# Two-layer trunk with convolution, attention, bidirectional SSD and squared-ReLU MLP branches

A Trainium2 kernel in Tile, and a series of changes to it. Each change is traced through the code, then its result is given.

The kernel runs two layers over 256 tokens, with x held transposed in SBUF as eight 128-row slabs. Weights stream in through `Stream.load`, are split into a high and a low F32R part, and each `product` adds three matmuls per slab into a PSUM bank that ScalarE and VectorE empty. TensorE is under `manual_schedule`, so its instructions keep the order in which the code traces them, while the other engines' ready work may be reordered. Attention, SSD and norm work sits in Python generators that `Slots` resumes at `tick()`, two ticks per `product`, so their matmuls fall between the weight matmuls. PSUM serves five tags (`mm`, `pt`, `fb`, `oy`, `s`), SBUF scratch comes from tags such as `t2` and `b8`, and Tile gives the waits for dependencies on tiles and slots.

## The inputs

The reference program's inputs, by name, type and shape:

~~~text
x: float32 [1, 256, 1024]
positions: int32 [1, 256]
mix_norm_w: float32 [2, 1024]
w_in: float32 [2, 1024, 14400]
conv_a_w: float32 [2, 3, 1024]
w_a_out: float32 [2, 1024, 1024]
w_b_out: float32 [2, 1024, 1024]
ssd_conv_w: float32 [2, 5, 3072]
ssd_conv_b: float32 [2, 3072]
ssd_a_log: float32 [2, 2, 32]
ssd_dt_bias: float32 [2, 2, 32]
ssd_d: float32 [2, 32]
ssd_norm_w: float32 [2, 2048]
w_c_out: float32 [2, 2048, 1024]
w_o: float32 [2, 1024, 1024]
mlp_norm_w: float32 [2, 1024]
w_ff1: float32 [2, 1024, 4096]
w_ff2: float32 [2, 4096, 1024]
final_norm_w: float32 [1024]
~~~

## The kernel

This version passes the check below.

~~~python
import heapq
import math
from contextlib import ExitStack
import numpy as np
import concourse.bass as bass
import concourse.tile as tile
from concourse import mybir
from concourse._compat import with_exitstack
F32 = mybir.dt.float32
F32R = mybir.dt.float32r
I32 = mybir.dt.int32
AF = mybir.ActivationFunctionType
ALU = mybir.AluOpType
PSUM = bass.MemoryType.PSUM
P = 128
D = 1024
S = 256
DEPTH = 2
KT = 8
HEADS = 16
FF = 4 * D
EPS = 1e-6
C_MIXW, C_MLPW, C_CONVA, C_SCW, C_SCB, C_SNW, C_SD, C_DTB, C_ALOG, C_SGN = (
    0, 8, 16, 40, 160, 184, 200, 216, 217, 218)
NSMALL = 219
K_ID, K_CNT, K_TRI, K_MSK, K_SEL, K_INVF, K_ROT, K_ROTC, K_RSGN = (
    0, 128, 640, 1152, 1408, 1472, 1473, 1474, 1475)
NCONST = 1476
SWAP = [j + 8 if j < 8 else j - 8 if j < 16 else j for j in range(32)]
TWO_PI = 2.0 * math.pi
PRIO_W = 300
T2 = 5
ATT_DELAY = 5
SSD_EVERY = 3
Y_DELAY = 6
SSD_RESUME = 5
SSD_START = 4
GN_DELAY = 9, 9
GN_DELAY2 = 6, 5
MASK_PE = (0,)
def _bits(v, n):
    m, e = math.frexp(v)
    return math.ldexp(round(m * 2.0**n), e - n)
PI_1 = _bits(TWO_PI, 11)
PI_2 = _bits(TWO_PI - PI_1, 11)
PI_3 = TWO_PI - PI_1 - PI_2
class Slots:
    def __init__(self):
        self.now, self.seq, self.heap = 0, 0, []
    def launch(self, job, delay=0):
        heapq.heappush(self.heap, (self.now + delay, self.seq, job))
        self.seq += 1
    def tick(self):
        self.now += 1
        while self.heap and self.heap[0][0] <= self.now:
            _, seq, job = heapq.heappop(self.heap)
            d = next(job, None)
            if d is not None:
                heapq.heappush(self.heap, (self.now + max(d, 1), seq, job))
    def until(self, done):
        while not done():
            assert self.heap
            self.tick()
@with_exitstack
def trunk_kernel(ctx: ExitStack, tc: tile.TileContext, xT, pos, wst, wdt, small, fin, consts, out):
    nc = tc.nc
    PE, ACT, DVE, POOL = nc.tensor, nc.scalar, nc.vector, nc.gpsimd
    cpool = ctx.enter_context(tc.tile_pool(name="cpool", bufs=1))
    b8 = ctx.enter_context(tc.tile_pool(name="b8", bufs=10))
    wraw = ctx.enter_context(tc.tile_pool(name="wraw", bufs=5))
    wspl = ctx.enter_context(tc.tile_pool(name="wspl", bufs=3))
    tmp = ctx.enter_context(tc.tile_pool(name="tmp", bufs=1))
    psp = ctx.enter_context(tc.tile_pool(name="psp", bufs=1, space=PSUM))
    ctx.enter_context(tc.manual_schedule(engines={mybir.EngineType.PE}))
    x = cpool.tile([P, KT, S], F32, name="x")
    cst = cpool.tile([P, NCONST], F32, name="cst")
    sm = [cpool.tile([P, NSMALL], F32, name=f"sm{l}") for l in range(DEPTH)]
    finw = cpool.tile([P, KT], F32, name="finw")
    posi = cpool.tile([P, S], I32, name="posi")
    FIRST = 10**6
    with tc.high_priority(offset=FIRST):
        nc.scalar.dma_start(sm[0], small[0])
    for c2, rank in enumerate((0, 2, 4, 5)):
        with tc.high_priority(offset=FIRST - 10000 * rank):
            nc.sync.dma_start(x[:, 2 * c2 : 2 * c2 + 2, :], xT[:, 2 * c2 : 2 * c2 + 2, :])
    with tc.high_priority(offset=FIRST - 60000):
        nc.sync.dma_start(cst, consts)
    nc.gpsimd.dma_start(posi, pos.to_broadcast([P, S]))
    nc.gpsimd.dma_start(sm[1], small[1])
    nc.gpsimd.dma_start(finw, fin)
    ident = cst[:, K_ID : K_ID + 128]
    cntm = cst[:, K_CNT : K_CNT + 512].rearrange("p (q k) -> p q k", q=2)
    tri = cst[:, K_TRI : K_TRI + 512].rearrange("p (j l) -> p j l", j=4)
    ones = cpool.tile([P, 2], F32, name="ones")
    POOL.memset(ones, 1.0)
    epsc = cpool.tile([P, 1], F32, name="epsc")
    POOL.memset(epsc, EPS)
    sel = cpool.tile([P, 64], F32R, name="sel")
    identr = cpool.tile([P, P], F32R, name="identr")
    mskr = cpool.tile([P, 4, P], F32R, name="mskr")
    cosT = cpool.tile([P, S], F32, name="cosT")
    sinT = cpool.tile([P, S], F32, name="sinT")
    def constants():
        ACT.copy(sel, cst[:, K_SEL : K_SEL + 64])
        ACT.copy(identr, ident)
        for j in range(4):
            ACT.copy(mskr[:, j, :], cst[:, K_MSK + 128 * (j // 2) : K_MSK + 128 * (j // 2) + 128])
    def bank(tag, bufs):
        return psp.tile([P, 512], F32, name=tag, tag=tag, bufs=bufs)
    def mmbank():
        return bank("mm", 3)
    def big(name, dt=F32R):
        return b8.tile([P, 8, 256], dt, name=name, tag="b8")
    def t2k(name):
        return tmp.tile([P, 2, 256], F32, name=name, tag="t2", bufs=T2)
    def halves(ps):
        return ps.rearrange("p (h s) -> p h s", h=2)
    slots = Slots()
    tick = slots.tick
    class Stream:
        def __init__(self, l):
            self.l, self.i = l, 0
        def load(self, src):
            rank = {(0, 1): 1, (0, 2): 3}.get((self.l, self.i))
            with tc.high_priority(offset=FIRST - 10000 * rank if rank else PRIO_W):
                raw = wraw.tile([P, 1024], F32, name="raw")
                nc.sync.dma_start(raw, src)
            with tc.high_priority(offset=PRIO_W):
                wh = wspl.tile([P, 1024], F32R, name="wh")
                wl = wspl.tile([P, 1024], F32R, name="wl")
                n = 512 if rank else 1024
                for i in range(0, 1024, n):
                    split_to(wh[:, i : i + n], wl[:, i : i + n], raw[:, i : i + n])
            return wh, wl
        def next(self):
            p, h = divmod(self.i, 2)
            self.i += 1
            return self.load(wst[self.l, p][:, h * 1024 : h * 1024 + 1024])
    def split_to(dst_h, dst_l, src):
        ACT.copy(dst_h, src)
        DVE.tensor_tensor(dst_l, src, dst_h.bitcast(F32), ALU.subtract)
    def product(ps, w, r, first=True, last=True):
        wh, wl = (t.rearrange("p (k c) -> p k c", k=8) for t in w)
        rh, rl = r
        for kt in range(8):
            PE.matmul(ps, wh[:, kt, :], rh[:, kt, :], start=first and kt == 0, stop=False)
            PE.matmul(ps, wh[:, kt, :], rl[:, kt, :], start=False, stop=False)
            PE.matmul(ps, wl[:, kt, :], rh[:, kt, :], start=False, stop=last and kt == 7)
            if kt % 4 == 3:
                tick()
    def chunks(st, n, r, kbs=None):
        ps = mmbank()
        for h in range(n):
            if kbs is None:
                product(ps[:, h * 256 : h * 256 + 256], st.next(), r)
            else:
                for kb in range(kbs):
                    product(ps[:, h * 256 : h * 256 + 256], st.next(), r[kb], kb == 0, kb == kbs - 1)
        return halves(ps)[:, 0:n, :]
    GROUPS = [(0, 2), (2, 2), (4, 2), (6, 1), (7, 1)]
    class Squares:
        def __init__(self):
            self.acc = tmp.tile([P, 2, 256], F32, name="sqa", bufs=2)
            self.n = 0
            self.late = []
        def add(self, c, late=False):
            n = c.shape[1]
            if late:
                sq = t2k("sq")
                ACT.activation(sq[:, 0, :], c[:, 0, :], AF.Square)
                self.late.append(sq[:, 0, :])
                return
            if self.n == 0:
                assert n == 2
                ACT.activation(self.acc, c, AF.Square)
            else:
                sq = t2k("sq")
                ACT.activation(sq[:, 0:n, :], c, AF.Square)
                a = self.acc[:, 0:n, :]
                DVE.tensor_tensor(a, a, sq[:, 0:n, :], ALU.add)
            self.n += n
        def mean(self, n, sqrt):
            parts = [self.acc[:, h, :] for h in range(2)] + self.late
            if not self.late:
                DVE.tensor_tensor(parts[0], parts[0], parts[1], ALU.add)
                parts = parts[:1]
            ps = bank("pt", 1)
            for i, a in enumerate(parts):
                for t in range(2):
                    PE.matmul(ps[:, t : t + 1], a[:, t * 128 : t * 128 + 128], ones[:, 0:1],
                              start=i == 0 and t == 0, stop=i == len(parts) - 1, skip_group_check=True)
            ms = tmp.tile([P, 2], F32, name="ms", bufs=2)
            rs = tmp.tile([P, 2], F32, name="rs", bufs=2)
            if sqrt:
                ACT.activation(ms, ps[:, 0:2], AF.Sqrt, bias=epsc, scale=1.0 / n)
            else:
                DVE.tensor_scalar(ms, ps[:, 0:2], 1.0 / n, EPS, ALU.mult, ALU.add)
            DVE.reciprocal(rs, ms)
            return rs
    def bcast_tokens(rs):
        ps = bank("pt", 1)
        for t in range(2):
            PE.matmul(ps[:, t * 128 : t * 128 + 128], rs[:, t : t + 1].to_broadcast([P, P]), ident,
                      start=True, stop=True)
        return ps[:, 0:256]
    def scaled_split(dst, kt, wcol):
        h, lo = dst
        ACT.activation(h[:, kt, :], x[:, kt, :], AF.Copy, scale=wcol)
        DVE.scalar_tensor_tensor(lo[:, kt, :], x[:, kt, :], wcol, h[:, kt, :].bitcast(F32),
                                 ALU.mult, ALU.subtract)
    def rotary_tables():
        pf = tmp.tile([P, S], F32, name="pf", tag="rt0")
        DVE.tensor_copy(pf, posi)
        ang = tmp.tile([P, S], F32, name="ang", tag="rt1")
        DVE.tensor_scalar(ang, pf, cst[:, K_INVF : K_INVF + 1], None, ALU.mult)
        MAG = 1.5 * 2.0**23
        k = tmp.tile([P, S], F32, name="rk", tag="rt2")
        DVE.tensor_scalar(k, ang, 1.0 / TWO_PI, MAG, ALU.mult, ALU.add)
        DVE.tensor_scalar(k, k, MAG, None, ALU.subtract)
        kh = tmp.tile([P, S], F32, name="rkh", tag="rt3")
        MAG2 = MAG * 4096.0
        DVE.tensor_scalar(kh, k, MAG2, None, ALU.add)
        DVE.tensor_scalar(kh, kh, MAG2, None, ALU.subtract)
        kl = tmp.tile([P, S], F32, name="rkl", tag="rt0")
        DVE.tensor_tensor(kl, k, kh, ALU.subtract)
        for kk, c in ((kh, PI_1), (kl, PI_1), (kh, PI_2), (kl, PI_2), (k, PI_3)):
            DVE.scalar_tensor_tensor(ang, kk, -c, ang, ALU.mult, ALU.add)
        lim = 3.1415925
        DVE.tensor_scalar(ang, ang, lim, -lim, ALU.min, ALU.max)
        sn = tmp.tile([P, S], F32, name="sn", tag="rt2")
        ACT.activation(sn, ang, AF.Sin)
        DVE.tensor_scalar(sinT, sn, cst[:, K_RSGN : K_RSGN + 1], None, ALU.mult)
        DVE.scalar_tensor_tensor(ang, ang, -1.0, ang, ALU.mult, ALU.max)
        DVE.tensor_scalar(ang, ang, -1.0, math.pi / 2, ALU.mult, ALU.add)
        cs = tmp.tile([P, S], F32, name="cs", tag="rt3")
        ACT.activation(cs, ang, AF.Sin)
        DVE.tensor_scalar(cosT, cs, cst[:, K_ROT : K_ROT + 1], cst[:, K_ROTC : K_ROTC + 1], ALU.mult, ALU.add)
    def layer(l, xw, squares):
        prm = sm[l]
        def col(c):
            return prm[:, c : c + 1]
        st = Stream(l)
        done = set()
        uh, ul = u = big("uh"), big("ul")
        norm = {}
        def norm_job():
            norm["rs"] = rs = squares.mean(D, True)
            yield 3
            pn = bcast_tokens(rs)
            for kt in range(KT):
                uf = tmp.tile([P, S], F32, name="uf", tag="cacc", bufs=2)
                DVE.scalar_tensor_tensor(uf, x[:, kt, :], col(C_MIXW + kt), pn, ALU.mult, ALU.mult)
                split_to(uh[:, kt, :], ul[:, kt, :], uf)
            if l == 0:
                constants()
                rotary_tables()
            done.add("u")
        slots.launch(norm_job(), 3)
        v = big("v", F32)
        vv = v.rearrange("p a b -> p (a b)").rearrange("p (t c) -> p t c", t=2)
        for c in range(4):
            ps = mmbank()
            ws = st.next(), st.next()
            for t in range(2):
                o_ = ps[:, t * 256 : t * 256 + 256]
                us = slice(t * 128, t * 128 + 128)
                for kb, w in enumerate(ws):
                    wh, wl = (t_.rearrange("p (k c) -> p k c", k=4) for t_ in w)
                    for k in range(4):
                        kt = 4 * kb + k
                        PE.matmul(o_, xw[0][:, kt, us], wh[:, k, :], start=kt == 0, stop=False)
                        PE.matmul(o_, xw[0][:, kt, us], wl[:, k, :], start=False, stop=False)
                        PE.matmul(o_, xw[1][:, kt, us], wh[:, k, :], start=False, stop=kt == 7)
                    tick()
            for t in range(2):
                ACT.activation(vv[:, t, c * 256 : c * 256 + 256], ps[:, t * 256 : t * 256 + 256], AF.Copy,
                               scale=norm["rs"][:, t : t + 1])
        assert "u" in done
        ssd = {}
        def dt_job(ps):
            r_ = tmp.tile([P, S], F32, name="dt_r", tag="rt0")
            DVE.tensor_scalar(r_, ps, col(C_DTB), None, ALU.add)
            ab = tmp.tile([P, S], F32, name="dt_ab", tag="rt1")
            DVE.scalar_tensor_tensor(ab, r_, -1.0, r_, ALU.mult, ALU.max)
            ex = tmp.tile([P, S], F32, name="dt_ex", tag="rt2")
            ACT.activation(ex, ab, AF.Exp, scale=-1.0)
            zero = tmp.tile([P, 1], F32, name="zero")
            dtcol = tmp.tile([P, 1], F32, name="dtcol")
            DVE.tensor_scalar(zero, ab[:, 0:1], 0.0, None, ALU.min)
            ACT.activation(dtcol, col(C_ALOG), AF.Exp, bias=zero)
            DVE.tensor_tensor(dtcol, dtcol, col(C_SGN), ALU.mult)
            DVE.tensor_scalar(ab, ex, 2.0, None, ALU.add)
            rc = tmp.tile([P, S], F32, name="dt_rc", tag="rt3")
            DVE.reciprocal(rc, ab)
            DVE.tensor_tensor(ex, ex, rc, ALU.mult)
            w_ = tmp.tile([P, S], F32, name="dt_w", tag="rt1")
            DVE.tensor_tensor(w_, ex, ex, ALU.mult)
            pl = tmp.tile([P, S], F32, name="dt_p", tag="rt3")
            DVE.tensor_scalar(pl, w_, 1.0 / 15.0, None, ALU.mult)
            for c in (13.0, 11.0, 9.0, 7.0, 5.0, 3.0):
                DVE.scalar_tensor_tensor(pl, pl, 1.0 / c, w_, ALU.add, ALU.mult)
            DVE.scalar_tensor_tensor(pl, pl, 1.0, ex, ALU.add, ALU.mult)
            DVE.tensor_scalar(r_, r_, 0.0, None, ALU.max)
            DVE.scalar_tensor_tensor(pl, pl, 2.0, r_, ALU.mult, ALU.add)
            DVE.tensor_scalar(pl, pl, dtcol, None, ALU.mult)
            yield 16
            tp = bank("pt", 1)
            for t in range(2):
                PE.transpose(tp[:, t * 128 : t * 128 + 128], pl[:, t * 128 : t * 128 + 128], ident)
            tpv = tp[:, 0:256].rearrange("p (t c) -> p t c", t=2)
            dtt = tmp.tile([P, 2, 128], F32, name="dtt", tag="rt2")
            DVE.tensor_scalar(dtt[:, :, 0:64], tpv[:, :, 0:64], 1.18e-38, None, ALU.max)
            DVE.tensor_copy(dtt[:, :, 64:128], tpv[:, :, 64:128])
            lnd = tmp.tile([P, 2, 64], F32, name="lnd")
            ACT.activation(lnd, dtt[:, :, 0:64], AF.Ln)
            yield 6
            pc = bank("pt", 1)
            pcv = pc[:, 0:128].rearrange("p (t c) -> p t c", t=2)
            for t in range(2):
                for d in range(2):
                    PE.matmul(pcv[:, t, d * 32 : d * 32 + 32], tri[:, 2 * d + t, :],
                              dtt[:, t, 64 + d * 32 : 96 + d * 32], start=True, stop=True)
            bs = tmp.tile([P, 2, 64], F32, name="bs")
            DVE.tensor_tensor(bs, lnd, pcv, ALU.subtract)
            chr_ = tmp.tile([P, 2, 64], F32R, name="chr")
            ACT.copy(chr_, pcv)
            cum2 = tmp.tile([P, 2, 128], F32, name="cum2", tag="rt1")
            DVE.tensor_copy(cum2[:, :, 0:64], chr_.bitcast(F32))
            DVE.tensor_tensor(cum2[:, :, 64:128], pcv, chr_.bitcast(F32), ALU.subtract)
            yield 10
            tp = bank("pt", 1)
            for t in range(2):
                PE.transpose(tp[:, t * 128 : t * 128 + 128], cum2[:, t, :], ident)
            chl = tmp.tile([P, S], F32R, name="chl")
            ACT.copy(chl, tp[:, 0:256])
            ssd["bs"], ssd["chl"] = bs, chl
        ps = mmbank()[:, 0:256]
        product(ps, st.load(wdt[l]), u)
        slots.launch(dt_job(ps))
        xs = [big(f"xs{i}", F32) for i in range(2)]
        def xsr(ct):
            return xs[ct // 8][:, ct % 8, :]
        def conv5(raw, wct):
            acc = tmp.tile([P, S], F32, name="cacc", bufs=2)
            wc = C_SCW + 5 * wct
            DVE.tensor_scalar(acc, raw, col(wc + 2), col(C_SCB + wct), ALU.mult, ALU.add)
            for j in (0, 1, 3, 4):
                lo, hi = max(0, 2 - j), min(S, S + 2 - j)
                DVE.scalar_tensor_tensor(acc[:, lo:hi], raw[:, lo + j - 2 : hi + j - 2], col(wc + j),
                                         acc[:, lo:hi], ALU.mult, ALU.add)
            ACT.activation(raw, acc, AF.Silu)
        def ssd_pair(g, hp, xt, cb, ar):
            bs, chl = ssd["bs"], ssd["chl"]
            ct = 4 * g + hp
            av = []
            for j in range(2):
                h = 2 * ct + j
                fb = bank("fb", 2)
                PE.matmul(fb[:, 0:256], sel[:, h : h + 1].to_broadcast([P, P]), chl, start=True, stop=True)
                PE.matmul(fb[:, 256:512], sel[:, 32 + h : 33 + h].to_broadcast([P, P]), chl,
                          start=False, stop=True, skip_group_check=True)
                a = ar[(2 * ct + j) % len(ar)]
                av.append(a)
                ACT.activation(a[:, 128:256], fb[:, 128:256], AF.Exp, bias=bs[:, 0, h : h + 1])
                ACT.activation(a[:, 256:384], fb[:, 256:384], AF.Exp, bias=bs[:, 1, 32 + h : 33 + h])
                lg = tmp.tile([P, 512], F32, name="lg", bufs=2)
                if j in MASK_PE:
                    yield 2
                    PE.matmul(fb, identr, mskr.rearrange("p j l -> p (j l)"), start=False, stop=True,
                              skip_group_check=True)
                for d in range(2):
                    for t in range(2):
                        q = slice((2 * d + t) * 128, (2 * d + t) * 128 + 128)
                        b = bs[:, t, 32 * d + h : 32 * d + h + 1]
                        if j in MASK_PE:
                            ACT.activation(lg[:, q], fb[:, q], AF.Exp, bias=b)
                        else:
                            DVE.scalar_tensor_tensor(lg[:, q], fb[:, q], b,
                                                     cst[:, K_MSK + 128 * d : K_MSK + 128 * d + 128],
                                                     ALU.add, ALU.add)
                if j not in MASK_PE:
                    ACT.activation(lg, lg, AF.Exp)
                DVE.tensor_tensor(a.rearrange("p (q l) -> p q l", q=4)[:, 0::3, :],
                                  lg[:, 0:256].rearrange("p (q l) -> p q l", q=2),
                                  lg[:, 256:512].rearrange("p (q l) -> p q l", q=2), ALU.add)
                DVE.tensor_tensor(a, a, cb, ALU.mult)
            yield Y_DELAY
            py = bank("oy", 1)
            for t in range(2):
                for j in range(2):
                    PE.matmul(py[j * 64 : j * 64 + 64, 0:256],
                              xt[:, t, hp * 128 + j * 64 : hp * 128 + j * 64 + 64],
                              av[j][:, t * 256 : t * 256 + 256], start=t == 0, stop=t == 1)
            xv = xsr(ct)
            DVE.scalar_tensor_tensor(xv, xv, col(C_SD + ct), py[:, 0:256], ALU.mult, ALU.add)
            done.add(("y", ct))
        def ssd_job():
            ar4 = big("ar", F32).rearrange("p (b c) s -> p b (c s)", b=4)
            ar2 = tmp.tile([P, 2, 512], F32, name="ar2")
            ar = [ar4[:, i, :] for i in range(4)] + [ar2[:, i, :] for i in range(2)]
            for g in range(4):
                bc = bcs[g]
                xt = tmp.tile([P, 2, 512], F32, name="xt", bufs=2)
                cb = tmp.tile([P, 512], F32, name="cb", bufs=2)
                for t in range(2):
                    tx = bank("pt", 1)
                    for j in range(4):
                        PE.transpose(tx[:, j * 128 : j * 128 + 128],
                                     xsr(4 * g + j)[:, t * 128 : 128 + t * 128], ident)
                    ACT.copy(xt[:, t, :], tx)
                    if t == 0:
                        pb = bank("s", 1)
                        for i in range(2):
                            PE.matmul(pb[:, i * 256 : i * 256 + 256], bc[:, 0, i * 128 : i * 128 + 128],
                                      bc[:, 1, :], start=True, stop=True)
                        ACT.copy(cb, pb)
                        yield 1
                for hp in range(4):
                    while "qk" in done and ("att", SSD_RESUME) not in done:
                        yield 1
                    slots.launch(ssd_pair(g, hp, xt, cb, ar), 1)
                    yield SSD_EVERY
        bcs = []
        ah, al = big("ah"), big("al")
        for g in range(4):
            bc = tmp.tile([P, 2, 256], F32, name="bc", bufs=4)
            bcs.append(bc)
            ACT.copy(bc, chunks(st, 2, u))
            conv5(bc[:, 0, :], 16 + g)
            conv5(bc[:, 1, :], 20 + g)
            av = []
            for q in range(2):
                t_ = t2k("ca")
                ACT.copy(t_, chunks(st, 2, u))
                av.append(t_)
                c0 = 4 * g + 2 * q
                ACT.copy(xs[c0 // 8][:, c0 % 8 : c0 % 8 + 2, :], chunks(st, 2, u))
                for h in range(2):
                    conv5(xsr(c0 + h), c0 + h)
            bgt, ca = av
            cx = t2k("cx")
            DVE.tensor_tensor(cx, chunks(st, 2, u), ca, ALU.mult)
            for h in range(2):
                wc = C_CONVA + 3 * (2 * g + h)
                DVE.tensor_scalar(ca[:, h, :], cx[:, h, :], col(wc + 1), None, ALU.mult)
                DVE.scalar_tensor_tensor(ca[:, h, 1:S], cx[:, h, 0 : S - 1], col(wc), ca[:, h, 1:S],
                                         ALU.mult, ALU.add)
                DVE.scalar_tensor_tensor(ca[:, h, 0 : S - 1], cx[:, h, 1:S], col(wc + 2), ca[:, h, 0 : S - 1],
                                         ALU.mult, ALU.add)
            DVE.tensor_tensor(ca, ca, bgt, ALU.mult)
            split_to(ah[:, 2 * g : 2 * g + 2, :], al[:, 2 * g : 2 * g + 2, :], ca)
        slots.launch(ssd_job(), SSD_START)
        mix = big("mix", F32)
        bh, bl = big("bh"), big("bl")
        def gate(dst):
            ACT.activation(dst, chunks(st, 2, u), AF.Tanh, scale=0.5)
        def gated(r):
            th = [None] * 5
            for c2 in range(-1, 4):
                if c2 < 3:
                    th[c2 + 1] = t2k("th")
                    gate(th[c2 + 1])
                if c2 >= 0:
                    yield c2, th[c2], chunks(st, 2, r)
        for c2, th, y in gated((ah, al)):
            DVE.scalar_tensor_tensor(mix[:, 2 * c2 : 2 * c2 + 2, :], th, 1.0, y, ALU.add, ALU.mult)
        scr = big("scr", F32).rearrange("p (b c) s -> p b c s", b=4)
        def attention(c, qk):
            scs, prts = [], []
            for j in range(2):
                rows = slice(j * 64, j * 64 + 64)
                sp = bank("s", 1)
                for t in range(2):
                    PE.matmul(sp[:, t * 256 : t * 256 + 256], qk[rows, 0, t * 128 : t * 128 + 128],
                              qk[rows, 1, :], start=True, stop=True)
                sc = scr[:, (2 * c + j) % 4]
                scs.append(sc)
                mx = tmp.tile([P, 2], F32, name="mx", bufs=4)
                den = tmp.tile([P, 2], F32, name="den", bufs=4)
                rden = tmp.tile([P, 2], F32, name="rden", bufs=4)
                for t in range(2):
                    DVE.tensor_tensor_reduce(sc[:, t, :], sp[:, t * 256 : t * 256 + 256], cntm[:, t, :],
                                             1.0, -3.0e38, ALU.add, ALU.max, mx[:, t : t + 1])
                DVE.tensor_scalar(mx, mx, -0.125, None, ALU.mult)
                for t in range(2):
                    ACT.activation(sc[:, t, :], sc[:, t, :], AF.Exp, bias=mx[:, t : t + 1], scale=0.125,
                                   accum_out=den[:, t : t + 1])
                DVE.reciprocal(rden, den)
                for t in range(2):
                    ACT.activation(sc[:, t, :], sc[:, t, :], AF.Copy, scale=rden[:, t : t + 1])
                if j == 0:
                    yield 2
            yield 3
            for j in range(2):
                tp = bank("pt", 1)
                for kb in range(2):
                    for t in range(2):
                        PE.transpose(tp[:, kb * 256 + t * 128 : kb * 256 + t * 128 + 128],
                                     scs[j][:, t, kb * 128 : kb * 128 + 128], ident)
                prt = tmp.tile([P, 512], F32, name="prt", bufs=3)
                prts.append(prt)
                ACT.copy(prt, tp)
                yield 2 + j
            po = bank("oy", 1)
            for kb in range(2):
                for j in range(2):
                    hd = 2 * c + j
                    PE.matmul(po[j * 64 : j * 64 + 64, 0:256], vv[:, kb, hd * 64 : hd * 64 + 64],
                              prts[j][:, kb * 256 : kb * 256 + 256], start=kb == 0, stop=kb == 1)
            ACT.copy(bh[:, c, :], po[:, 0:256])
            DVE.tensor_tensor(bl[:, c, :], po[:, 0:256], bh[:, c, :].bitcast(F32), ALU.subtract)
            done.add(("att", c))
            if c == 7:
                done.add("attention")
        done.add("qk")
        cosb = cosT.unsqueeze(1).to_broadcast([P, 2, 256])
        sinb = sinT.unsqueeze(1).to_broadcast([P, 2, 256])
        for c in range(8):
            psv = chunks(st, 2, u)
            qk = tmp.tile([P, 2, 256], F32, name="qk", bufs=2)
            sw = t2k("sw")
            DVE.tensor_tensor(qk, psv, cosb, ALU.mult)
            DVE.stream_shuffle(sw, psv, SWAP)
            DVE.tensor_tensor(sw, sw, sinb, ALU.mult)
            DVE.tensor_tensor(qk, qk, sw, ALU.add)
            slots.launch(attention(c, qk), ATT_DELAY)
        gb = big("gb", F32)
        for c2 in range(4):
            gate(gb[:, 2 * c2 : 2 * c2 + 2, :])
        slots.until(lambda: "attention" in done)
        for c2 in range(4):
            th, m = (t_[:, 2 * c2 : 2 * c2 + 2, :] for t_ in (gb, mix))
            DVE.scalar_tensor_tensor(th, th, 1.0, chunks(st, 2, (bh, bl)), ALU.add, ALU.mult)
            DVE.tensor_tensor(m, m, th, ALU.add)
        ch = [big(f"ch{i}") for i in range(2)]
        cl = [big(f"cl{i}") for i in range(2)]
        def group_norm(g, xg, sq):
            last = g == 3
            with tc.high_priority(offset=2 * PRIO_W if last else 0):
                rs = sq.mean(512, True)
            yield GN_DELAY2[last]
            with tc.high_priority(offset=2 * PRIO_W if last else 0):
                pn = bcast_tokens(rs)
                for j in range(4):
                    ct = 4 * g + j
                    xv = xg[:, j, :]
                    DVE.scalar_tensor_tensor(xv, xv, col(C_SNW + ct), pn, ALU.mult, ALU.mult)
                    split_to(ch[ct // 8][:, ct % 8, :], cl[ct // 8][:, ct % 8, :], xv)
            done.add(("norm", g))
        for g in range(4):
            xg = xs[g // 2][:, (4 * g) % 8 : (4 * g) % 8 + 4, :]
            sq = Squares()
            for q in range(2):
                sz = t2k("sz")
                ACT.activation(sz, chunks(st, 2, u), AF.Silu)
                slots.until(lambda: ("y", 4 * g + 2 * q + 1) in done and ("y", 4 * g + 2 * q) in done)
                xq = xg[:, 2 * q : 2 * q + 2, :]
                DVE.tensor_tensor(xq, xq, sz, ALU.mult)
                sq.add(xq)
            slots.launch(group_norm(g, xg, sq), GN_DELAY[g == 3])
        gc = big("gc", F32)
        for c2 in range(4):
            gate(gc[:, 2 * c2 : 2 * c2 + 2, :])
        slots.until(lambda: ("norm", 3) in done)
        mh, ml = big("mh"), big("ml")
        for c0, n in GROUPS:
            y = chunks(st, n, [(ch[0], cl[0]), (ch[1], cl[1])], 2)
            sl = slice(c0, c0 + n)
            DVE.scalar_tensor_tensor(gc[:, sl, :], gc[:, sl, :], 1.0, y, ALU.add, ALU.mult)
            m = mix[:, sl, :]
            DVE.tensor_tensor(m, m, gc[:, sl, :], ALU.add)
            ACT.mul(mh[:, sl, :], m, 0.5)
            DVE.scalar_tensor_tensor(ml[:, sl, :], m, 0.5, mh[:, sl, :].bitcast(F32), ALU.mult, ALU.subtract)
        xm = big("xh"), big("xl")
        sq = Squares()
        for c0, n in GROUPS:
            y = chunks(st, n, (mh, ml))
            xv = x[:, c0 : c0 + n, :]
            DVE.tensor_tensor(xv, xv, y, ALU.add)
            for kt in range(c0, c0 + n):
                scaled_split(xm, kt, col(C_MLPW + kt))
            sq.add(xv)
        r2 = tmp.tile([P, S], F32, name="r2", tag="rt0")
        def mlp_norm():
            rs = sq.mean(D, False)
            yield 3
            ACT.copy(r2, bcast_tokens(rs))
            done.add("r2")
        slots.launch(mlp_norm(), 4)
        sh = [big(f"sh{i}") for i in range(4)]
        sl_ = [big(f"sl{i}") for i in range(4)]
        for c2 in range(16):
            y = chunks(st, 2, xm)
            r1 = t2k("r1")
            ACT.activation(r1, y, AF.Relu)
            hs = sh[c2 // 4][:, (2 * c2) % 8 : (2 * c2) % 8 + 2, :]
            ls = sl_[c2 // 4][:, (2 * c2) % 8 : (2 * c2) % 8 + 2, :]
            ACT.activation(hs, r1, AF.Square)
            DVE.tensor_tensor(r1, r1, r1, ALU.mult)
            DVE.tensor_tensor(ls, r1, hs.bitcast(F32), ALU.subtract)
        assert "r2" in done
        nxt = (big("xwh"), big("xwl")) if l + 1 < DEPTH else None
        squares = Squares()
        for c0, n in GROUPS:
            y = chunks(st, n, list(zip(sh, sl_)), 4)
            t2 = t2k("t2")[:, 0:n, :]
            DVE.tensor_tensor(t2, y, r2.unsqueeze(1).to_broadcast([P, n, 256]), ALU.mult)
            xv = x[:, c0 : c0 + n, :]
            DVE.tensor_tensor(xv, xv, t2, ALU.add)
            if nxt:
                for kt in range(c0, c0 + n):
                    scaled_split(nxt, kt, sm[l + 1][:, C_MIXW + kt : C_MIXW + kt + 1])
            squares.add(xv, late=nxt is None and c0 == 7)
            if c0 == 4:
                load_sqrt(squares.acc[:, 0, 0:1])
        return nxt, squares
    warm = cpool.tile([P, 1], F32, name="warm")
    def load_sqrt(a):
        ACT.activation(warm, a, AF.Sqrt)
    load_sqrt(epsc)
    xw = big("xwh"), big("xwl")
    squares = Squares()
    for c2 in range(4):
        for kt in (2 * c2, 2 * c2 + 1):
            scaled_split(xw, kt, sm[0][:, C_MIXW + kt : C_MIXW + kt + 1])
        squares.add(x[:, 2 * c2 : 2 * c2 + 2, :])
    for l in range(DEPTH):
        xw, squares = layer(l, xw, squares)
    pn = bcast_tokens(squares.mean(D, True))
    for kt in range(KT):
        DVE.scalar_tensor_tensor(x[:, kt, :], x[:, kt, :], finw[:, kt : kt + 1], pn, ALU.mult, ALU.mult)
        if kt % 2:
            eng = nc.sync if kt % 4 == 1 else nc.scalar
            eng.dma_start(out[:, kt - 1 : kt + 1, :], x[:, kt - 1 : kt + 1, :])
def _blocks(w):
    k, n = w.shape
    return w.reshape(k // 1024, 8, P, n // P, P).transpose(3, 0, 2, 1, 4)
def _weight_stream(w_in, w_a, w_b, w_c, w_o, w1, w2):
    seq = []
    oa, oq, oz, ox, og = 0, 3072, 6144, 8192, 11328
    inb = {o: _blocks(w_in[:, o : o + n])[:, 0] for o, n in
           ((oa, 3072), (oq, 2048), (oz, 2048), (ox, 3072), (og, 3072))}
    wv = w_in[:, oq + 2048 : oq + 3072].reshape(2, 4, P, 4, 256).transpose(3, 0, 2, 1, 4)
    for c in range(4):
        seq += [wv[c, 0], wv[c, 1]]
    xb, ab = inb[ox], inb[oa]
    for g in range(4):
        seq += [xb[16 + g], xb[20 + g], ab[2 * g], ab[2 * g + 1]]
        seq += [xb[4 * g], xb[4 * g + 1], ab[8 + 2 * g], ab[9 + 2 * g]]
        seq += [xb[4 * g + 2], xb[4 * g + 3], ab[16 + 2 * g], ab[17 + 2 * g]]
    def branch(gi, w):
        wb = _blocks(w)
        for c in range(-1, 4):
            if c < 3:
                seq.extend([inb[og][8 * gi + 2 * c + 2], inb[og][8 * gi + 2 * c + 3]])
            if c >= 0:
                seq.extend([wb[2 * c, 0], wb[2 * c + 1, 0]])
    branch(0, w_a)
    for c in range(8):
        seq += [inb[oq][c], inb[oq][8 + c]]
    seq += list(inb[og][8:16]) + list(_blocks(w_b)[:, 0])
    seq += list(inb[oz]) + list(inb[og][16:24])
    for w in (w_c, w_o, w1, w2):
        wb = _blocks(w)
        for c in range(wb.shape[0]):
            seq += list(wb[c])
    n = len(seq)
    out = np.empty((n // 2, P, 2, 1024), np.float32)
    for i, b in enumerate(seq):
        out[i // 2, :, i % 2, :] = b.reshape(P, 1024)
    return out.reshape(n // 2, P, 2048)
def _constants():
    c = np.zeros((P, NCONST), np.float32)
    i = np.arange(P)
    c[:, K_ID : K_ID + 128] = np.eye(P)
    q = np.arange(S)[:, None]
    k = np.arange(S)[None, :]
    cnt = (np.abs(q - k) <= 64).astype(np.int64) + (q % 4 == k % 4) + (q % 16 == k % 16)
    lg = np.where(cnt > 0, 8.0 * np.log(np.maximum(cnt, 1)), -1e30).astype(np.float32)
    c[:, K_CNT : K_CNT + 512] = lg.reshape(2, P, S).transpose(1, 0, 2).reshape(P, 512)
    t, l = i[:, None], i[None, :]
    for j, m in enumerate((-(t > l).astype(np.float32), t <= l, t >= l, -(t < l).astype(np.float32))):
        c[:, K_TRI + 128 * j : K_TRI + 128 * j + 128] = m
    c[:, K_MSK : K_MSK + 128] = np.where(l >= t, 0.0, -1e30)
    c[:, K_MSK + 128 : K_MSK + 256] = np.where(l <= t, 0.0, -1e30)
    c[:, K_SEL : K_SEL + 64] = np.concatenate([np.eye(64), np.eye(64)])
    inv = np.array([1.0, 0.1939227432012558, 0.03760603070259094, 0.007292664609849453, 0.0014142135623842478,
                    0.00027424818836152554, 5.3182957344688475e-05, 1.0313385246263351e-05], np.float32)
    d = i % 64
    rot = d < 16
    c[:, K_INVF] = np.where(rot, inv[d % 8], 0.0)
    c[:, K_ROT] = rot
    c[:, K_ROTC] = ~rot
    c[:, K_RSGN] = np.where(d < 8, -1.0, np.where(rot, 1.0, 0.0))
    return c
def _cm(v):
    return np.moveaxis(v.reshape(v.shape[:-1] + (-1, P)), -1, 0)
def kernel(**inputs):
    import concourse.bacc as bacc
    from concourse.bass_utils import run_bass_kernel_spmd
    a = {k: np.asarray(v) for k, v in inputs.items()}
    wst = np.stack([
        _weight_stream(a["w_in"][l], a["w_a_out"][l], a["w_b_out"][l], a["w_c_out"][l], a["w_o"][l],
                       a["w_ff1"][l], a["w_ff2"][l]) for l in range(DEPTH)])
    dtw = a["w_in"][:, :, 11264:11328]
    dtw = np.concatenate([dtw, dtw], axis=2)
    wdt = np.stack([_blocks(dtw[l])[0, 0].reshape(P, 1024) for l in range(DEPTH)])
    small = np.zeros((DEPTH, P, NSMALL), np.float32)
    for l in range(DEPTH):
        s = small[l]
        s[:, C_MIXW : C_MIXW + 8] = _cm(a["mix_norm_w"][l])
        s[:, C_MLPW : C_MLPW + 8] = _cm(a["mlp_norm_w"][l])
        s[:, C_CONVA : C_CONVA + 24] = _cm(a["conv_a_w"][l]).transpose(0, 2, 1).reshape(P, 24)
        s[:, C_SCW : C_SCW + 120] = _cm(a["ssd_conv_w"][l]).transpose(0, 2, 1).reshape(P, 120)
        s[:, C_SCB : C_SCB + 24] = _cm(a["ssd_conv_b"][l])
        s[:, C_SNW : C_SNW + 16] = _cm(a["ssd_norm_w"][l])
        s[:, C_SD : C_SD + 16] = _cm(np.repeat(a["ssd_d"][l], 64))
        s[:, C_DTB] = np.tile(a["ssd_dt_bias"][l].reshape(64), 2)
        s[64:, C_ALOG] = a["ssd_a_log"][l].reshape(64)
        s[:64, C_SGN] = 1.0
        s[64:, C_SGN] = -1.0
    fin = np.ascontiguousarray(_cm(a["final_norm_w"]))
    xT = np.ascontiguousarray(a["x"][0].T.reshape(KT, P, S).transpose(1, 0, 2))
    pos = np.ascontiguousarray(a["positions"].reshape(1, S))
    feeds = [("xT", xT), ("pos", pos), ("wst", wst), ("wdt", wdt), ("small", small), ("fin", fin),
             ("consts", _constants())]
    nc = bacc.Bacc("TRN2", target_bir_lowering=False, num_devices=1)
    arrays, args = {}, []
    for name, arr in feeds:
        arr = np.ascontiguousarray(arr)
        arrays[f"in_{name}_dram"] = arr
        args.append(nc.dram_tensor(f"in_{name}_dram", arr.shape, mybir.dt.from_np(arr.dtype),
                                   kind="ExternalInput").ap())
    args.append(nc.dram_tensor("out_0_dram", (P, KT, S), F32, kind="ExternalOutput").ap())
    with tile.TileContext(nc) as tc:
        trunk_kernel(tc, *args)
    r = run_bass_kernel_spmd(nc, [arrays], core_ids=[0])
    o = np.asarray(r.results[0]["out_0_dram"]).reshape(P, KT, S)
    return np.ascontiguousarray(o.transpose(2, 1, 0).reshape(1, S, D))
~~~

## The check

Each version is built for the chip and then run in the instruction-level simulator with its race detector on. The run must end, and the outputs must be finite and agree with the reference within bounds. A version can fail by a data race (a PSUM bank conflict among them), a semaphore race, a deadlock, NaN or inf, wrong values, a read of memory that it has not written, or a refusal by the build. The simulator fills memory that was never written with NaN and refuses most reads of bytes that still belong to an earlier tile. Tile gives a tile its slot at its first write; tiles of one tag take their slots in the order in which the code first writes them, while other ready work may be reordered; a deadlock over slots is found when the kernel is built.

## Change 1, to the kernel above

~~~diff
--- before.py
+++ after.py
@@ -108,7 +108,7 @@
     def bank(tag, bufs):
         return psp.tile([P, 512], F32, name=tag, tag=tag, bufs=bufs)
     def mmbank():
-        return bank("mm", 3)
+        return bank("mm", 4)
     def big(name, dt=F32R):
         return b8.tile([P, 8, 256], dt, name=name, tag="b8")
     def t2k(name):
@@ -252,7 +252,6 @@
                 DVE.scalar_tensor_tensor(uf, x[:, kt, :], col(C_MIXW + kt), pn, ALU.mult, ALU.mult)
                 split_to(uh[:, kt, :], ul[:, kt, :], uf)
             if l == 0:
-                constants()
                 rotary_tables()
             done.add("u")
         slots.launch(norm_job(), 3)
~~~

The change gives the `mm` tag four PSUM buffers instead of three and drops the `constants()` call from `norm_job`. Two things are to be checked: whether the banks of the tags `mm`, `pt`, `fb`, `oy` and `s` together fit in PSUM, and whether `sel`, `identr` and `mskr` are written before the matmuls of `ssd_pair` read them.

`bank` asks `psp` for `[P, 512]` tiles in F32, which is 2048 bytes per partition: one whole bank. The Trainium skill's page on PSUM gives 8 banks of 2 KiB, 16 KiB per partition. Each tag has its own set of buffers: the calls now ask for `mm` 4, `pt` 1, `fb` 2, `oy` 1 and `s` 1. The sum is 9 banks, 18 KiB per partition, against 16 KiB. The other tags already take 5 banks, so `mm` can reach 3 and no more. The pool `psp` cannot be laid out, and the build stops there.

`constants()` contains the only writes of `sel`, `identr` and `mskr`, and the removed line in `norm_job` was its only call. `ssd_pair` still passes `sel[:, h : h + 1]`, `identr` and `mskr` to `PE.matmul`, so three operands would be read that nothing has written. This is a second, independent fault. The pool's size is settled during the build, and the ninth bank is likely met first.

Verdict: the build refuses it.

Result: the version was refused by the build.

~~~text
ValueError: Not enough space for pool "psp" with 18 kb per partition, max_allocated=0 in MemoryType.PSUM. There was 8 banks left
  Pool allocated at kernel.py:73
  line 735, in kernel: trunk_kernel(tc, *args)
~~~

## Change 2, to the kernel above

~~~diff
--- before.py
+++ after.py
@@ -467,12 +467,13 @@
         scr = big("scr", F32).rearrange("p (b c) s -> p b c s", b=4)
         def attention(c, qk):
             scs, prts = [], []
-            for j in range(2):
-                rows = slice(j * 64, j * 64 + 64)
-                sp = bank("s", 1)
-                for t in range(2):
-                    PE.matmul(sp[:, t * 256 : t * 256 + 256], qk[rows, 0, t * 128 : t * 128 + 128],
+            sps = [bank("s", 1), bank("fb", 2)]
+            for t in range(2):
+                for j in range(2):
+                    rows = slice(j * 64, j * 64 + 64)
+                    PE.matmul(sps[j][:, t * 256 : t * 256 + 256], qk[rows, 0, t * 128 : t * 128 + 128],
                               qk[rows, 1, :], start=True, stop=True)
+            for j, sp in enumerate(sps):
                 sc = scr[:, (2 * c + j) % 4]
                 scs.append(sc)
                 mx = tmp.tile([P, 2], F32, name="mx", bufs=4)
@@ -488,8 +489,7 @@
                 DVE.reciprocal(rden, den)
                 for t in range(2):
                     ACT.activation(sc[:, t, :], sc[:, t, :], AF.Copy, scale=rden[:, t : t + 1])
-                if j == 0:
-                    yield 2
+            yield 2
             yield 3
             for j in range(2):
                 tp = bank("pt", 1)
~~~

The change issues both heads' score matmuls at the start of `attention`, into an `s` bank and an `fb` bank, and moves `yield 2` behind both softmaxes. Two things are to be checked: whether each `fb` slot is freed without needing a later TensorE instruction, and whether each quarter of `scr` is transposed before the pair two steps later is traced writing it.

The second head's `fb` tile is read only by two `DVE.tensor_tensor_reduce` calls. They need the scores, `cntm`, one of four `mx` slots, which ScalarE and VectorE give back, and a quarter of `scr` last read by transposes of pair c-2. `ssd_pair` holds a tile for its mask matmul over `yield 2`, but pairs start at least 3 ticks apart, so one slot at most is held that way. Its `j` = 1 tile is emptied by ScalarE and VectorE. At any moment, then, at least one of the two `fb` slots returns without a TensorE instruction still to come. The `s` tile has the same kind of readers.

Each `chunks(st, 2, u)` makes 4 ticks, so attention jobs are launched 4 ticks apart. Counted from its launch, pair c traces both softmaxes at tick 5, waits 2 and 3, then transposes head 0 at 10 and head 1 at 12. Quarters `(2 * c + j) % 4` recur every second pair; pair c+2, launched 8 ticks later, writes them at 13. Both transposes are traced before that write, so each reads its own pair's probabilities.

Verdict: it passes the check.

Result: the version passed the check.

## Change 3, on top of change 2

~~~diff
--- before.py
+++ after.py
@@ -467,7 +467,7 @@
         scr = big("scr", F32).rearrange("p (b c) s -> p b c s", b=4)
         def attention(c, qk):
             scs, prts = [], []
-            sps = [bank("s", 1), bank("fb", 2)]
+            sps = [bank("s", 2), bank("s", 2)]
             for t in range(2):
                 for j in range(2):
                     rows = slice(j * 64, j * 64 + 64)
~~~

The change takes both score banks of `attention` from the tag `s` with two buffers, instead of one from `s` and one from `fb`. Two things are to be checked: whether the `mm`, `pt`, `fb`, `oy` and `s` buffers together fit in PSUM's eight banks, and whether the `bank("s", 1)` call in `ssd_job` is compatible with the new count for that tag.

The buffers asked for are `mm` 3, `pt` 1, `fb` 2, `oy` 1 and `s` 2; `ssd_pair` still uses `bank("fb", 2)`, so that tag does not shrink. At 2 KiB each this is 9 banks against the 8 of PSUM. That is a fault of the pool as a whole, which the layout of `psp` would show once its tags are collected.

In `ssd_job` the line `pb = bank("s", 1)` is unchanged, while `sps` now holds `bank("s", 2)` twice. Both reach `psp.tile` with the same tag, and one tag stands for one set of slots with one count. `ssd_job` is launched with `SSD_START` = 4, so it makes its first `s` tile at tick 4 of the 32 ticks in `gated`. `attention(0)` is launched after 36 ticks with `ATT_DELAY` = 5 and starts at tick 41, from a `tick()` inside `product`. There the tag already has one buffer and the call asks for two. The contradiction is met at that call, while the kernel is still being traced, so it precedes the ninth bank.

Verdict: the build refuses it.

Result: the version was refused by the build.

~~~text
AssertionError: In a pool, same tags must have the same bufs, align_bytes and offset, but bufs 2 != 1 or align_bytes 32 != 32 or offset None != None for s
  line 150, in product: tick()
  line 57, in tick: d = next(job, None)
  line 470, in attention: sps = [bank("s", 2), bank("s", 2)]
  line 109, in bank: return psp.tile([P, 512], F32, name=tag, tag=tag, bufs=bufs)
~~~

## Change 4, to the kernel above

~~~diff
--- before.py
+++ after.py
@@ -488,8 +488,7 @@
                 DVE.reciprocal(rden, den)
                 for t in range(2):
                     ACT.activation(sc[:, t, :], sc[:, t, :], AF.Copy, scale=rden[:, t : t + 1])
-                if j == 0:
-                    yield 2
+            yield 2
             yield 3
             for j in range(2):
                 tp = bank("pt", 1)
~~~

The change moves `yield 2` in `attention` from between the two heads to after both, so the second head's scores follow the first's without a pause. Two things are to be checked: whether the single `s` bank is freed for the second head without a later TensorE instruction, and whether each quarter of `scr` is transposed before the pair two steps later is traced writing it.

Head 0 and head 1 each call `bank("s", 1)` and now do so in one resumption, so TensorE has two matmuls of head 0 followed directly by two of head 1. Head 1's first write waits for head 0's tile. That tile's only readers are two `DVE.tensor_tensor_reduce` calls, which need head 0's scores, `cntm`, an `mx` slot and quarter `(2 * c) % 4` of `scr`. The four `mx` slots come back through VectorE and the ScalarE `AF.Exp` calls. The quarter was last read by pair c-2's transposes, which stand earlier in TensorE's order. TensorE pauses, and nothing behind the pause is needed to end it.

Four ticks separate the launches of successive pairs, because `chunks(st, 2, u)` runs two `product` calls of two ticks. From its launch, pair c traces both softmaxes at 5, resumes at 7, and after `yield 3` transposes head 0 at 10; `yield 2 + j` puts head 1 at 12. Pair c+2 is launched at 8 and writes the same two quarters at 13. Tick 12 comes before 13, so no quarter is overwritten before its transposes are traced.

Verdict: it passes the check.

Result: the version passed the check.

## Change 5, on top of change 2

~~~diff
--- before.py
+++ after.py
@@ -489,7 +489,8 @@
                 DVE.reciprocal(rden, den)
                 for t in range(2):
                     ACT.activation(sc[:, t, :], sc[:, t, :], AF.Copy, scale=rden[:, t : t + 1])
-            yield 2
+                if j == 0:
+                    yield 2
             yield 3
             for j in range(2):
                 tp = bank("pt", 1)
~~~

The change puts `yield 2` in `attention` back between the two heads' softmaxes, while both heads' score matmuls stay at the start. Two things are to be checked: whether the `fb` tile holding the second head's scores can be read and freed when `ssd_pair` work is issued during that yield, and whether an `ssd_pair` tile awaiting its mask matmul leaves `attention` an obtainable `fb` slot.

Pair c issues its score matmuls 5 ticks after its launch and traces the second head's reductions at 7, after `yield 2`. Count from the launch of `ssd_job`: `gated` takes 32 ticks, then `"qk"` is in `done`. The ninth `ssd_pair`, started at 32, is the last before `ssd_job` polls for `("att", SSD_RESUME)`. Pair c is launched at 36 + 4c, so pair 5 ends at 71 and pair 7 reads its second tile at 71. `ssd_job` sees the entry at 72 and its next pair starts at 73. No `ssd_pair` matmul therefore falls inside that yield. Besides their scores, `cntm` and an `mx` slot, the reductions need a `scr` quarter transposed for pair c-2 at tick 4 after pair c's launch, which is earlier in TensorE's order.

The ninth `ssd_pair` issues its mask matmul at 34 and its second `fb` tile in the same resumption. `attention(0)` first asks for `fb` at 41. By then both earlier tiles have every TensorE instruction they need issued, and ScalarE and VectorE empty them. Later attention pairs take a slot every 4 ticks, with each tile's readers traced 2 ticks after its matmuls, so two slots suffice.

Verdict: it passes the check.

Result: the version passed the check.
